# A change to a kernel

A Trainium2 kernel in raw Bass. Each change is traced through the code before it is run; then its result is given, and at the end why.

## The inputs

From the reference program:

~~~python
D_MODEL = 1024
BATCH = 1
SEQ = 256
DEPTH = 1
RWKV_HEADS = 8
RWKV_HD = 64
RWKV_W = RWKV_HEADS * RWKV_HD
DECAY_LORA = 64
ICLR_LORA = 64
VRES_LORA = 32
GATE_LORA = 128
LNX_EPS = 64e-5
SB_HEADS = 8
SB_HD = 64
SB_W = SB_HEADS * SB_HD
SB_BLOCK = 128
MEM_LEN = 256
MEM_HEADS = 4
MEM_HD = 128
MEM_W = MEM_HEADS * MEM_HD
N_BRANCH = 3
BRANCH_W = 512
D_FF = 2816
CONV_W = 3
NORM_EPS = 1e-6
RWKV_SPLITS = (RWKV_W, RWKV_W, RWKV_W, DECAY_LORA, ICLR_LORA, GATE_LORA)
RWKV_COLS = sum(RWKV_SPLITS)
IN_COLS = RWKV_COLS + 3 * SB_W + MEM_W + N_BRANCH * D_MODEL
D_MIX = D_MODEL
ATTN_HEADS = 8
ATTN_HD = 64
ATTN_W = ATTN_HEADS * ATTN_HD
MOBA_BLOCK = 256
MOBA_TOPK = 3
Q_BLOCK = 128
REC_HEADS = 4
REC_DK = 128
REC_DV = 128
REC_W = REC_HEADS * REC_DK
REC_VW = REC_HEADS * REC_DV
REC_CHUNK = 64
PEER_HEADS = 8
PEER_NKEYS = 128
PEER_N = PEER_NKEYS * PEER_NKEYS
PEER_DKEY = 256
PEER_TOPK = 16
PEER_TOKEN_BLOCK = 128
IN_COLS_2 = sum(IN_WIDTHS)
_drawn_inputs = setup_inputs
def setup_inputs(seed=0):
    out = dict(first_inputs(seed))
    for name, value in second_inputs(seed + 1).items():
        if name != "x":
            out[name + "_2"] = value
    return out
def setup_inputs(seed=0):
    import zlib
    import numpy as np
    out = dict(_drawn_inputs(seed))
    spreads = {}
    factors = {'decay_w2': 6.478,
     'iclr_a0': 4.214,
     'k_k': 29.915,
     'k_a': 2.948,
     'lnx_g': 13.854,
     'lnx_b': 30.951,
     'sb_q_norm_g': 18.298,
     'sb_k_norm_g': 15.928,
     'mem_norm_g': 8.0,
     'mem_q_norm_g': 8.0,
     'mem_k_norm_g': 8.0,
     'conv_b': 11.8,
     'rec_lb_logits_2': 3.026,
     'rec_norm_g_2': 46.088,
     'norm2_g_2': 47.09,
     'norm2_g': 4.732,
     'norm1_g_2': 2.788}
    for name, (base, spread) in spreads.items():
        noise = np.random.default_rng([zlib.crc32(name.encode()), seed]).standard_normal(out[name].shape)
        drawn = base * np.exp(spread * noise) if base else spread * noise
        out[name] = __import__('jax').numpy.asarray(drawn.astype(out[name].dtype))
    for name, factor in factors.items():
        out[name] = (out[name] * factor).astype(out[name].dtype)
    return out
~~~

## The kernel

This version passes the check below. Parts that the changes do not touch are left out, as marked.

~~~python
import numpy as np
import concourse.bass as bass
from concourse import mybir
F32 = mybir.dt.float32
U32 = mybir.dt.uint32
F32R = mybir.dt.float32r
ALU = mybir.AluOpType
ACT = mybir.ActivationFunctionType
AX = mybir.AxisListType
P = 128
T = 256
D = 1024
KT = D // P
RH, RHD = 8, 64
SH, SHD = 8, 64
MH, MHD = 4, 128
MEM = 256
FF = 2816
FT = FF // P
BH, BHD = 8, 64
GH = 4
NK, TOPK, PH = 128, 16, 8
SLOTS = 4
PAGE = 8 * P
BIG = 3.0e38
DECAY_SCALE = -float(np.exp(-0.5))
N_IN_A, N_SBV, N_MK, N_MV, N_GATE = 26, 4, 4, 4, 24
N_BR, N_OUT, N_UP, N_DOWN = 12, 8, 2 * FT, FT
N_IN2, N_TOK2, N_OUT2, N_WQ = 20, 8, 8, 16
STAGES = ["in_a", "sbv", "mk", "mv", "gate", "branch", "out", "up", "down", "in2", "tok2", "out2", "wq"]
COUNTS = [N_IN_A, N_SBV, N_MK, N_MV, N_GATE, N_BR, N_OUT, N_UP, N_DOWN, N_IN2, N_TOK2, N_OUT2, N_WQ]
PAGE0 = {s: sum(COUNTS[:i]) for i, s in enumerate(STAGES)}
N_PAGES = sum(COUNTS)
SPLIT0 = PAGE0["branch"]
TILED = [s for s in STAGES if s != "branch"]
TILES = {s: 8 if s == "down" else COUNTS[STAGES.index(s)] for s in TILED}
TILE0 = {s: sum(TILES[x] for x in TILED[:i]) for i, s in enumerate(TILED)}
OWNER = [(s, i) for s in TILED for i in range(TILES[s])]
DOWN_END = [PAGE0["down"] + (FT * (j + 1) - 1) // 8 + 1 for j in range(KT)]
VECS = [("mu", 14), ("norm1_g", 8), ("decay_w0", 4), ("iclr_a0", 4), ("k_k", 4), ("k_a", 4), ("r_k", 4),
        ("lnx_g", 4), ("lnx_b", 4), ("sb_q_g", 1), ("sb_k_g", 1), ("mem_g", 8), ("mem_q_g", 1), ("mem_k_g", 1),
        ("norm2_g", 8), ("conv_w0", 2 * FT), ("conv_w1", 2 * FT), ("conv_w2", 2 * FT), ("conv_b", 2 * FT),
        ("norm1_g_2", 8), ("lb0", 4), ("lb1", 4), ("rec_g", 4), ("norm2_g_2", 8), ("normf_g", 8)]
VCOL = {n: sum(c for _, c in VECS[:i]) for i, (n, _) in enumerate(VECS)}
N_VEC = sum(c for _, c in VECS)
LEVELS = [1, 2, 4, 8, 16, 32, 64]
C_IDENT, C_ONES, C_BLK64, C_INCL, C_STRICT, C_SUFFIX, C_LEVEL = [P * i for i in range(7)]
C_ALIBI = C_LEVEL + P * len(LEVELS)
C_IOTA = C_ALIBI + 2 * T
N_CONST = C_IOTA + TOPK
SQ = {n: i + 1 for i, n in enumerate(["kk", "bonus", "sbq", "sbk", "mq", "mk", "gn_var", "hn"])}
SUM = {n: i + 1 for i, n in enumerate(["kk", "bonus", "sbq", "sbk", "mq", "mk", "gn_mean", "gn_var", "hn"])}
ROOT = {n: i + 1 for i, n in enumerate(["kk", "sbq", "sbk", "mq", "mk", "gn_var", "hn"])}
# ... lines 54 to 71 left out
def build(nc, A):
    sems = {}
    def S(name):
        if name not in sems:
            sems[name] = nc.semaphore(name).__enter__()
        return sems[name]
    def sb(name, shape, dt=F32):
        return nc.sbuf_tensor(name, shape, dt).__enter__()[tuple(slice(None) for _ in shape)]
# ... lines 80 to 84 left out
    ARENA = 41200
    bank = [nc.psum_tensor(f"bank{i}", [P, 512], F32).__enter__() for i in range(8)]
    def room(name, size):
        space = nc.sbuf_tensor(name, [P, size], F32)
        whole = space.__enter__()
        def at(off, *shape):
            n = int(np.prod(shape))
            assert off + n <= size, (name, off, n)
            v = whole[:, off:off + n]
            if len(shape) == 2:
                v = v.rearrange("p (a b) -> p a b", b=shape[1])
            if len(shape) == 3:
                v = v.rearrange("p (a b c) -> p a b c", b=shape[1], c=shape[2])
            if len(shape) == 4:
                v = v.rearrange("p (a b c d) -> p a b c d", b=shape[1], c=shape[2], d=shape[3])
            return v
        return space, at
    space1, at = room("arena_mix", ARENA)
    def two(ap, b):
        return ap.rearrange("p (a b) -> p a b", b=b)
    def cst(c, n=P):
        return const[:, c:c + n]
    ident, ones, blk64 = cst(C_IDENT), cst(C_ONES), cst(C_BLK64)
    def many(ap, n):
        return ap.unsqueeze(1).broadcast_to([ap.shape[0], n, ap.shape[1]])
    def each(ap, n):
        return ap.unsqueeze(2).broadcast_to([ap.shape[0], ap.shape[1], n])
    def V(name, i=0):
        return vec[:, VCOL[name] + i:VCOL[name] + i + 1]
    memn = at(0, KT, T)
    proj = at(2048, N_IN_A, T)
    sbv = at(8704, 4, 2, P)
    mk = at(9728, 4, T)
    mv = at(10752, 4, 2, P)
    gates = at(11776, N_GATE, T)
    ys = at(17920, 12, T)
    W0 = 20992
    raw_r, raw_k, raw_v = proj[:, 0:4, :], proj[:, 4:8, :], proj[:, 8:12, :]
    tmp1, tmp2, tmp3 = at(W0, 4, T), at(W0 + 1024, 4, T), at(W0 + 2048, 4, T)
    logw, iclr, cc, kk = (at(W0 + 3072 + 1024 * i, 4, T) for i in range(4))
    shift_d = at(W0, 14, T)
    bT, kT, bonus, gT = (at(W0 + 7168 + 1024 * i, 4, T) for i in range(4))
    AR = at(W0 + 11264, 4, 2, 2, P)
    Vtok = at(W0 + 13312, 2, 512)
    Btok, Ktok = at(W0 + 14336, 512), at(W0 + 14848, 512)
    S1 = at(W0 + 15360, 4, 64)
    fac = at(W0 + 15616, 4, 1)
    mid = at(W0 + 15620, 8)
    lora_w = at(W0 + 15640, 2, 512)
    Y = at(W0 + 16664, 4, T)
    free = [W0 + 512 * i for i in range(14)] + [W0 + 17688, W0 + 18200] + [2048 + 512 * i for i in range(6)] \
        + [512 * i for i in range(4)] + [11776 + 8 * T + 512 * i for i in range(6)]
    MT, DD, DT, PP, CT, RB, KA, RK = ([at(free[4 * b + g], 4, P) for g in range(4)] for b in range(8))
    Gs, Us = at(W0 + 18712, 512), at(W0 + 19224, 512)
    Vtok_sq = logw
    norm_at = [(at(W0, KT, T), at(W0 + 2048, T), at(W0 + 9728, T)),
               (at(W0 + 7168, KT, T), at(W0 + 9216, T), at(W0 + 9472, T))]
    xg = at(W0 + 10240, KT, T)
    mem_raw = at(W0 + 4096, KT, T)
    zc = 3 * P
    sbz, sba, sbb = at(W0, 8, zc), at(W0 + 3072, 8, zc), at(W0 + 6144, 8, zc)
    att_z = [at(W0 + 10000 + 512 * i, 2, T) for i in range(2)]
    att_p = [at(W0 + 11024 + 512 * i, 2, T) for i in range(2)]
    att_t = [at(W0 + 12048 + 512 * i, 2, T) for i in range(2)]
    att_m = [at(W0 + 13072 + 8 * i, 2) for i in range(2)]
    att_s = [at(W0 + 13090 + 8 * i, 2) for i in range(2)]
    att_r = [at(W0 + 13110 + 8 * i, 2) for i in range(2)]
    merged = at(W0, KT, T)
    gated = at(W0 + 2048, 2, T)
    inv_at = {"sbq": at(17920, 4, T), "sbk": at(18944, 4, T), "mq": at(19968, 4, T), "mk": Y}
    space1.__exit__(None, None, None)
    w_hi, w_lo = (sb(n, [P, SLOTS, PAGE], F32R) for n in ("w_hi", "w_lo"))
    x_hi, x_lo = (sb(n, [P, KT, T], F32R) for n in ("x_hi", "x_lo"))
    YS_AT = W0 + 13400
    TYPED0 = 2 * SLOTS * PAGE + 2 * KT * T
    def typed(start, names, tiles):
        space = [nc.sbuf_tensor("under_" + names[0], [P, start - TYPED0], F32)] \
            + [nc.sbuf_tensor(n, [P, tiles, T], F32R) for n in names]
        out = [m.__enter__()[tuple(slice(None) for _ in range(d))] for m, d in zip(space, (2, 3, 3))]
        for m in reversed(space):
            m.__exit__(None, None, None)
        return out[1:]
    ys_hi, ys_lo = typed(YS_AT, ("ys_hi", "ys_lo"), 12)
    mg_hi, mg_lo = typed(YS_AT, ("mg_hi", "mg_lo"), KT)
    cat_hi, cat_lo = typed(TYPED0 + 9216, ("cat_hi", "cat_lo"), KT)
    ff_space = [nc.sbuf_tensor(n, [P, FT, T], F32R) for n in ("ff_hi", "ff_lo")]
    ff_hi, ff_lo = (m.__enter__()[:, :, :] for m in ff_space)
    space2, at2 = room("arena_ffn", 8192)
    HU, UU = 3, 6
    up_h, up_u, up_s, glu = at2(0, HU, T), at2(768, UU, T), at2(2304, 2, T), at2(2816, 2, T)
    norm_at += [(at2(3328, KT, T), at2(5376, T), at2(5632, T))]
    space2.__exit__(None, None, None)
    for m in reversed(ff_space):
        m.__exit__(None, None, None)
    _, at3 = room("arena_block2", ARENA - 2 * SLOTS * PAGE - 2 * KT * T)
    pj = at3(0, N_IN2, T)
    tok2 = at3(5120, 8, 2, P)
    cat = at3(7168, 8, T)
    bias_h = at3(9216, 8, 2 * T)
    hw = 13312
    hq, hk, hcum, hE, hQ, hK, hf = (at3(hw + 1024 * i, 4, T) for i in range(7))
    hacc = at3(hw + 7168, 2, 4, P)
    hx = at3(hw + 8192, 4, P)
    hmul = at3(hw + 8704, 8, P)
    lbv = at3(hw + 9728, 16)
    AT2 = hw + 9744
    att_z = [att_z, [at3(AT2 + 512 * i, 2, T) for i in range(2)]]
    att_p = [att_p, [at3(AT2 + 1024 + 512 * i, 2, T) for i in range(2)]]
    att_t = [att_t, [at3(AT2 + 2048 + 512 * i, 2, T) for i in range(2)]]
    att_m = [att_m, [at3(AT2 + 3072 + 2 * i, 2) for i in range(2)]]
    att_s = [att_s, [at3(AT2 + 3076 + 2 * i, 2) for i in range(2)]]
    att_r = [att_r, [at3(AT2 + 3080 + 2 * i, 2) for i in range(2)]]
    ATT = {"mem": 0, "moba": 1}
    norm_at += [(at3(20992, KT, T), at3(26140, T), at3(26396, T)), (at3(20992, KT, T), at3(23040, T), at3(23296, T)),
                (at3(20992, KT, T), at3(23040, T), at3(23296, T))]
    rtok = at3(26652, 4)
    qp = at3(0, N_WQ, T)
    subk = at3(4096, N_WQ, NK)
    scores = at3(6144, 2, N_WQ, NK)
    work = at3(10240, T)
    htok = at3(10496, 2, D)
    cand = at3(12544, T)
    top_v, top_f = at3(12800, 2, TOPK), at3(12832, 2, TOPK)
    top_i = at3(12864, 2, TOPK).bitcast(U32)
    sel_v, pos_u = at3(12896, TOPK), at3(12912, TOPK).bitcast(U32)
    place_u, place_f = at3(12928, 2, TOPK).bitcast(U32), at3(12960, 2, TOPK)
    key_f = at3(12992, 2 * TOPK)
    eqm = at3(13024, 2, TOPK, TOPK)
    soft = at3(13536, 2 * PH, TOPK)
    rsum, rinv = at3(13792, 2 * PH), at3(13808, 1)
    UVS = 8
    e_act, e_gelu = at3(13812, UVS), at3(13820, UVS)
    gate_p = at3(13828, 2, P)
    eidx = at3(14084, 2, P).bitcast(U32)
    uv = [at3(14340 + 2 * D * i, 2 * D) for i in range(UVS - 3)] + [at3(2 * D * i, 2 * D) for i in range(3)]
    yt = at3(24580, 2, D)
    junk = at3(26628, D)
    diag = at3(27652, UVS, P)
    def bank_free(eng, tile):
        if tile >= SLOTS:
            stage, i = OWNER[tile - SLOTS]
            eng.wait_ge(S(stage + "_out"), i + 1)
    def bank_of(stage, i):
        return bank[(TILE0[stage] + i) % SLOTS]
    def done(eng, ins, sem, n):
        ins.then_inc(S(sem), 1)
        eng.wait_ge(S(sem), n)
    def chain(eng, name):
        n = [0]
        def step(ins):
            n[0] += 1
            done(eng, ins, name, n[0])
        return step
    def barrier(eng, k):
        eng.drain().then_inc(S("phase_done"), 1)
        eng.wait_ge(S("phase_done"), 3 * k)
    block = nc.Block().__enter__()
    @block.sync
    def _(sp):
        for half in range(2):
            r = slice(4 * half, 4 * half + 4)
            sp.dma_start(x[:, r, :], A["xT"][:, r, :]).then_inc(S(f"x_in{half}"), 16)
        def load(slot, page, n):
            sp.dma_start(ring[:, slot, :], page).then_inc(S(f"page_in{slot}"), 16)
# ... lines 249 to 260 left out
    def _(pe):
        mm = nc.tensor.matmul
        def page_ready(page):
            if page >= SPLIT0:
                pe.wait_ge(S("lo_ready"), page - SPLIT0 + 1)
            else:
                pe.wait_ge(S(f"page_in{page % SLOTS}"), 16 * (page // SLOTS + 1))
        def products(page, hi, lo):
            slot = page % SLOTS
            if page < SPLIT0:
                return [(ring[:, slot, :], hi)]
            return [(w_hi[:, slot, :], hi), (w_hi[:, slot, :], lo), (w_lo[:, slot, :], hi)]
        def linear(stage, hi, lo=None, by_token=False, part=None, ready=None):
            first, n = part or (0, TILES[stage])
            for b in range(first, first + n):
                page = PAGE0[stage] + b
                page_ready(page)
                bank_free(pe, TILE0[stage] + b)
                out, ways = bank_of(stage, b), products(page, hi, lo)
                for tt in range(2 if by_token else 1):
                    for k in range(KT):
# ... lines 282 to 291 left out
        def down():
            for j in range(KT):
                bank_free(pe, TILE0["down"] + j)
                out = bank_of("down", j)
                for k in range(FT):
                    n = FT * j + k
# ... lines 298 to 300 left out
                    if j == 0:
                        pe.wait_ge(S("ff_split"), k + 1)
                    for n_, (w, y) in enumerate(products(page, ff_hi, ff_lo)):
                        last = mm(out[:, 0:T], w[:, at * P:(at + 1) * P], y[:, k, :], start=k == 0 and n_ == 0,
                                  stop=k == FT - 1 and n_ == 2)
                    if at == 7:
                        last.then_inc(S("page_done"), 1)
        def wide(page0, n, hi, lo=None):
            for k in range(n):
                page_ready(page0 + k)
                ways = products(page0 + k, hi, lo)
                for j in range(KT):
                    for n_, (w, y) in enumerate(ways):
                        last = mm(bank[j][:, 0:T], w[:, j * P:(j + 1) * P], y[:, k, :], start=k == 0 and n_ == 0,
                                  stop=k == n - 1 and n_ == len(ways) - 1)
                last.then_inc(S("page_done"), 1)
        def norm_sum(i):
            for k in range(KT):
                if i < 5:
                    pe.wait_ge(S(f"sq{i}"), k + 1)
                elif k == 0:
                    pe.wait_ge(S("sq5"), 1)
                last = mm(bank[4][:, 0:T], ones, norm_at[i][0][:, k, :], start=k == 0, stop=k == KT - 1)
            last.then_inc(S("norm_sum"), 1)
        def token_scale(i, b):
            for tt in range(2):
                last = nc.tensor.transpose(bank[b][:, tt * P:(tt + 1) * P], norm_at[i][2][:, tt * P:(tt + 1) * P], ident)
            last.then_inc(S("rtok_up"), 1)
        def head_sum(name, mat, src, b0, wait=True):
            if wait:
                pe.wait_ge(S("head_sq"), SQ[name])
            for j in range(2):
                last = mm(bank[b0 + j][:, :], mat, src[:, 2 * j:2 * j + 2, :], start=True, stop=True)
            last.then_inc(S("head_sum"), 1)
# ... lines 335 to 478 left out
        def att_score(name, n, hd, q, k, h):
            ft, o = h // (P // hd), (h % (P // hd)) * hd
            for tt in range(2):
                last = mm(bank[4 + h % 2][:, tt * T:(tt + 1) * T], q[o:o + hd, ft, tt * P:(tt + 1) * P], k[o:o + hd, ft, :],
                          start=True, stop=True)
            last.then_inc(S("att_s"), 1)
# ... lines 485 to 513 left out
        linear("out", mg_hi, mg_lo)
        linear("up", x_hi, x_lo, part=(0, 1), ready="x2_split")
        norm_sum(2)
        linear("up", x_hi, x_lo, part=(1, N_UP - 1))
        down()
        linear("in2", x_hi, x_lo, part=(0, 1), ready="x3_split")
# ... lines 520 to 591 left out
            def add(slot, i, start, stop):
                pe.wait_ge(S("diag_ready"), i)
                for j in range(2):
                    last = mm(y[j][:, :], diag[:, slot, :], uv[slot][:, D + j * 512:D + (j + 1) * 512], start=start, stop=stop)
                last.then_inc(S("row_used"), 1)
# ... lines 597 to 611 left out
    def _(act):
        step = chain(act, "act_step")
        A_ = nc.scalar.activation
# ... lines 615 to 620 left out
        def norm_root(i):
            act.wait_ge(S("norm_mean"), i + 1)
            A_(norm_at[i][1], norm_at[i][1], ACT.Sqrt).then_inc(S("norm_root"), 1)
        def norm_tile(i, stage, k, gain):
            act.wait_ge(S(stage + "_out"), k + 1)
            A_(x_hi[:, k, :], x[:, k, :], ACT.Identity, scale=V(gain, k)).then_inc(S(f"x{i}_hi"), 1)
            A_(norm_at[i][0][:, k, :], x[:, k, :], ACT.Square).then_inc(S(f"sq{i}"), 1)
        def take_rtok(col, b):
            act.wait_ge(S("rtok_up"), col + 1)
            A_(rtok[:, 2 * col:2 * col + 2].unsqueeze(2), two(bank[b][:, 0:T], P)[:, :, 0:1], ACT.Copy).then_inc(S("rtok_in"), 1)
        def head_root(name, dst):
            act.wait_ge(S("head_mean"), ROOT[name])
            A_(dst, dst, ACT.Sqrt).then_inc(S("head_root"), 1)
        def high(page):
            act.wait_ge(S(f"page_in{page % SLOTS}"), 16 * (page // SLOTS + 1))
            act.wait_ge(S("page_done"), page - 3)
            A_(w_hi[:, page % SLOTS, :], ring[:, page % SLOTS, :], ACT.Copy).then_inc(S("hi_ready"), 1)
        def high_ahead(page):
            if page >= SPLIT0 and page + 3 < N_PAGES:
                high(page + 3)
        def take(stage, dst, func=ACT.Copy, part=None):
            first, n = part or (0, TILES[stage])
            for b in range(first, first + n):
                page = PAGE0[stage] + b
                high_ahead(page)
                act.wait_ge(S("page_done"), page + 1)
                A_(dst[:, b, :], bank_of(stage, b)[:, 0:T], func).then_inc(S(stage + "_out"), 1)
        def flat(v):
            return v.rearrange("p a b c -> p a (b c)")
        for k in range(KT):
            if k % 4 == 0:
                act.wait_ge(S(f"x_in{k // 4}"), 16)
            A_(norm_at[0][0][:, k, :], x[:, k, :], ACT.Square).then_inc(S("sq0"), 1)
        norm_root(0)
        act.wait_ge(S("mem_in"), 16)
        for k in range(KT):
            A_(norm_at[1][0][:, k, :], mem_raw[:, k, :], ACT.Square).then_inc(S("sq1"), 1)
        norm_root(1)
        act.wait_ge(S("const_in"), 16)
# ... lines 660 to 664 left out
        for ft in range(4):
            col = (ft % 2) * T
            A_(logw[:, ft, :], bank[4 + ft // 2][:, col:col + T], ACT.Sigmoid, bias=V("decay_w0", ft))
            last = A_(iclr[:, ft, :], bank[6 + ft // 2][:, col:col + T], ACT.Sigmoid, bias=V("iclr_a0", ft))
        last.then_inc(S("lora_taken"), 1)
        take("sbv", flat(sbv))
        take("mk", mk)
        act.wait_ge(S("gate_up"), 1)
        A_(gT[:, 0:2, :], two(bank[4][:, :], T), ACT.Copy)
        A_(gT[:, 2:4, :], two(bank[5][:, :], T), ACT.Copy).then_inc(S("gate_taken"), 1)
        head_root("kk", tmp2)
        take("mv", flat(mv))
# ... lines 677 to 680 left out
        act.wait_ge(S("exp_to_used"), 1)
        A_(tmp2, cc, ACT.Exp, scale=-1.0).then_inc(S("exp_from"), 1)
        A_(tmp3, logw, ACT.Exp).then_inc(S("exp_before"), 1)
        act.wait_ge(S("fac_ready"), 1)
# ... lines 685 to 690 left out
        for tt in range(2):
            A_(Vtok[:, tt, :], bank[4 + tt][:, :], ACT.Copy)
        act.wait_ge(S("bktok"), 1)
        A_(Btok, bank[6][:, :], ACT.Copy)
        A_(Ktok, bank[7][:, :], ACT.Copy)
        barrier(act, 1)
        for G in range(4):
            act.wait_ge(S("inv_flip"), G + 1)
            A_(DD[G], two(bank[2 * G][:, :], P), ACT.Copy).then_inc(S("inv_flip_copied"), 1)
        for lv in range(6):
            for G in range(4):
                act.wait_ge(S("cd"), 4 * lv + G + 1)
                A_(PP[G], two(bank[2 * G][:, :], P), ACT.Copy).then_inc(S("cd_copied"), 1)
        for c in range(2):
            act.wait_ge(S("g_up"), c + 1)
            gp = Gs.rearrange("p (f o i) -> p f o i", o=2, i=64)
            A_(gp[:, :, 0, :], two(bank[0][:, 0:T], 64), ACT.Copy, scale=-1.0)
            A_(gp[:, :, 1, :], two(bank[4][:, 0:T], 64), ACT.Copy, scale=-1.0).then_inc(S("g_copied"), 1)
            act.wait_ge(S("u_up"), c + 1)
            A_(Us, bank[1][:, :], ACT.Copy).then_inc(S("u_copied"), 1)
            act.wait_ge(S("y_up"), c + 1)
            A_(Y[:, :, c * P:(c + 1) * P], two(bank[2][:, :], P), ACT.Copy).then_inc(S("y_copied"), 1)
        head_root("gn_var", tmp2)
        barrier(act, 2)
        for h in range(SH):
            act.wait_ge(S("sbz_up"), h + 1)
            A_(sbz[:, h, :], bank[4 + h % 4][:, 0:zc], ACT.Copy).then_inc(S("sbz_taken"), 1)
        for half in range(2):
            r = slice(4 * half, 4 * half + 4)
            act.wait_ge(S("sb_negabs"), half + 1)
            step(A_(sba[:, r, :], sba[:, r, :], ACT.Exp))
            A_(sba[:, r, :], sba[:, r, :], ACT.Ln, bias=1.0).then_inc(S("sb_log"), 1)
        take("gate", gates, ACT.Sigmoid, part=(8, 4))
        take("gate", gates, ACT.Sigmoid, part=(12, 4))
        act.wait_ge(S("sb_logit"), 1)
        A_(sba[:, :, :], sba[:, :, :], ACT.Exp).then_inc(S("sb_exp"), 1)
        take("gate", gates, ACT.Sigmoid, part=(16, 4))
        for ft in range(4):
            act.wait_ge(S("sbo_up"), 2 * ft + 2)
            last = A_(ys[:, 4 + ft, :], bank[4 + ft][:, 0:T], ACT.Copy)
        last.then_inc(S("sbo_taken"), 1)
        def att_exp(name, h):
            act.wait_ge(S("att_z"), HEAD0[name] + h + 1)
            for tt in range(2):
                last = A_(att_p[ATT[name]][h % 2][:, tt, :], att_z[ATT[name]][h % 2][:, tt, :], ACT.Exp, bias=att_m[ATT[name]][h % 2][:, tt:tt + 1],
                          accum_out=att_s[ATT[name]][h % 2][:, tt:tt + 1])
            last.then_inc(S("att_e"), 1)
        def att_take(name, hd, dst, h):
            ft, o = h // (P // hd), (h % (P // hd)) * hd
            act.wait_ge(S("att_t"), HEAD0[name] + h + 1)
            A_(att_t[ATT[name]][h % 2], two(bank[6][:, :], T), ACT.Copy).then_inc(S("att_tc"), 1)
            act.wait_ge(S("att_o"), HEAD0[name] + h + 1)
            A_(dst[o:o + hd, ft, :], bank[7][o:o + hd, 0:T], ACT.Copy).then_inc(S("att_oc"), 1)
        att_exp("mem", 0)
        take("gate", gates, ACT.Sigmoid, part=(20, 4))
        for h in range(MH):
            if h + 1 < MH:
                att_exp("mem", h + 1)
            att_take("mem", MHD, ys[:, 8:12, :], h)
        barrier(act, 3)
        for page in range(SPLIT0, SPLIT0 + 3):
            high(page)
        for page in range(PAGE0["branch"], PAGE0["out"]):
            high_ahead(page)
        for j in range(KT):
            high_ahead(PAGE0["out"] + j)
            if j:
                norm_tile(2, "out", j - 1, "norm2_g")
        norm_tile(2, "out", KT - 1, "norm2_g")
        high_ahead(PAGE0["up"])
        norm_root(2)
        def up_centre(b):
            act.wait_ge(S("up_out"), b + 1)
            if b >= UU:
                act.wait_ge(S("glu_done"), (b - UU) // 2 + 1)
            A_(up_u[:, b % UU, :], up_h[:, b % HU, :], ACT.Identity, bias=V("conv_b", b), scale=V("conv_w2", b))\
                .then_inc(S("conv_centre"), 1)
        def up_gate(p):
            act.wait_ge(S("conv_done"), 2 * p + 1)
            if p >= 2:
                act.wait_ge(S("glu_done"), p - 1)
            A_(up_s[:, p % 2, :], up_u[:, 2 * p % UU, :], ACT.Silu).then_inc(S("glu_sig"), 1)
        def up_high(p):
            act.wait_ge(S("glu_done"), p + 1)
            A_(ff_hi[:, p, :], glu[:, p % 2, :], ACT.Copy).then_inc(S("ff_high"), 1)
        for b in range(N_UP):
            if b:
                high_ahead(PAGE0["up"] + b)
            up_centre(b)
            if b % 2 and b >= 3:
                up_high((b - 3) // 2)
            if b % 2:
                up_gate((b - 1) // 2)
        high_ahead(PAGE0["down"])
        up_high(FT - 1)
        for page in range(PAGE0["down"] + 1, PAGE0["in2"]):
            high_ahead(page)
            for j in range(KT):
                if DOWN_END[j] == page - 1:
                    norm_tile(3, "down", j, "norm1_g_2")
        for j in range(KT):
            if DOWN_END[j] >= PAGE0["in2"] - 1:
                norm_tile(3, "down", j, "norm1_g_2")
        high_ahead(PAGE0["in2"])
        norm_root(3)
        for b in range(1, 12):
            high_ahead(PAGE0["in2"] + b)
        act.wait_ge(S("in2_out"), 12)
        act.wait_ge(S("lb_diff"), 1)
        A_(hE, pj[:, 4:8, :], ACT.Sigmoid)
        A_(hQ, pj[:, 0:4, :], ACT.Sigmoid)
        A_(hK, pj[:, 8:12, :], ACT.Sigmoid)
        A_(lbv[:, 4:8], lbv[:, 0:4], ACT.Sigmoid).then_inc(S("h_sig"), 1)
        for b in range(12, N_IN2):
            high_ahead(PAGE0["in2"] + b)
        take_rtok(0, 5)
        act.wait_ge(S("rtok_in"), 1)
        for i in range(N_TOK2):
            page, tt = PAGE0["tok2"] + i, i % 2
            high_ahead(page)
            act.wait_ge(S("page_done"), page + 2 - tt)
            A_(tok2[:, i - tt:i - tt + 2, tt, :], two(bank_of("tok2", i)[:, 0:2 * P], P), ACT.Copy, scale=rtok[:, tt:tt + 1])\
                .then_inc(S("tok2_out"), 1)
        act.wait_ge(S("h_f"), 1)
        A_(hE, hf, ACT.Ln).then_inc(S("h_log"), 1)
        barrier(act, 4)
        att_exp("moba", 0)
        for lv in range(9):
            if lv < 8:
                act.wait_ge(S("h_diff"), lv + 1)
                A_(hE, hE, ACT.Exp).then_inc(S("h_exp"), 1)
                if lv + 1 < BH:
                    att_exp("moba", lv + 1)
                att_take("moba", BHD, cat[:, 0:4, :], lv)
        head_root("hn", hE)
        barrier(act, 5)
        act.dma_start(subk, A["subkT"]).then_inc(S("subk_in"), 16)
        for j in range(KT):
            high_ahead(PAGE0["out2"] + j)
            if j:
                norm_tile(4, "out2", j - 1, "norm2_g_2")
        norm_tile(4, "out2", KT - 1, "norm2_g_2")
        high_ahead(PAGE0["wq"])
        norm_root(4)
        def take_wq(b):
            if b:
                high_ahead(PAGE0["wq"] + b)
            act.wait_ge(S("page_done"), PAGE0["wq"] + b + 1)
            A_(qp[:, b, :], bank_of("wq", b)[:, 0:T], ACT.Copy).then_inc(S("wq_out"), 1)
        take_wq(0)
        take_wq(1)
        take_rtok(1, 5)
        take_wq(2)
        take_wq(3)
        act.wait_ge(S("rtok_in"), 2)
        act.wait_ge(S("htok_up"), 1)
        for tt in range(2):
            for j in range(2):
                last = A_(htok[:, tt, j * 512:(j + 1) * 512], bank[4 + 2 * tt + j][:, :], ACT.Copy)
        last.then_inc(S("htok_in"), 1)
        for c in range(4):
# ... lines 852 to 854 left out
            for tt in range(2):
                act.wait_ge(S("score_up"), 2 * c + tt + 1)
                A_(scores[:, tt, 4 * c:4 * c + 4, :], two(bank[4 + (2 * c + tt) % 4][:, :], NK), ACT.Copy, scale=rtok[:, 2 + tt:3 + tt])\
                    .then_inc(S("score_taken"), 1)
        def soft_exp(j):
            act.wait_ge(S("soft_in"), j + 1)
            A_(soft[:, j, :], soft[:, j, :], ACT.Exp, accum_out=rsum[:, j:j + 1]).then_inc(S("soft_exp"), 1)
# ... lines 862 to 871 left out
        for tt in range(2):
            for j in range(2):
                last = A_(yt[:, tt, j * 512:(j + 1) * 512], bank[2 * tt + j][:, :], ACT.Copy)
        last.then_inc(S("y_tok"), 1)
        norm_root(5)
    @block.vector
    def _(dve):
        step = chain(dve, "dve_step")
        v = nc.vector
        tt_ = v.tensor_tensor
        stt = v.scalar_tensor_tensor
        ts = v.tensor_scalar
        def norm_mean(i):
            dve.wait_ge(S("norm_sum"), i + 1)
            ts(norm_at[i][1], bank[4][:, 0:T], 1.0 / D, 1e-6, ALU.mult, ALU.add).then_inc(S("norm_mean"), 1)
        def norm_inv(i):
            dve.wait_ge(S("norm_root"), i + 1)
            done(dve, v.reciprocal(norm_at[i][2], norm_at[i][1]), "norm_inv", i + 1)
        def norm_apply(i, src, gain, dst, out_sem="norm_out"):
            for k in range(KT):
                last = stt(dst[:, k, :], src[:, k, :], V(gain, k), norm_at[i][2], ALU.mult, ALU.mult)
            last.then_inc(S(out_sem), 1)
        def norm_low(i, k, gain):
            dve.wait_ge(S(f"x{i}_hi"), k + 1)
            stt(x_lo[:, k, :], x[:, k, :], V(gain, k), x_hi[:, k, :].bitcast(F32), ALU.mult, ALU.subtract)\
                .then_inc(S(f"x{i}_split"), 1)
        def take(stage, i, b, dst):
            dve.wait_ge(S("page_done"), PAGE0[stage] + b + 1)
            tt_(dst[:, b, :], bank_of(stage, b)[:, 0:T], norm_at[i][2], ALU.mult).then_inc(S(stage + "_out"), 1)
        def split(src, hi, lo):
            step(v.tensor_copy(hi, src))
            return tt_(lo, src, hi.bitcast(F32), ALU.subtract)
        def head_inv(name, src, sq, root, b0, scale, eps):
            tt_(sq, src, src, ALU.mult).then_inc(S("head_sq"), 1)
            head_mean(name, root, b0, scale, eps)
            head_recip(name, root)
        def head_mean(name, root, b0, scale, eps):
            dve.wait_ge(S("head_sum"), SUM[name])
            for j in range(2):
                last = ts(root[:, 2 * j:2 * j + 2, :], two(bank[b0 + j][:, :], T), scale, eps, ALU.mult, ALU.add)
            last.then_inc(S("head_mean"), 1)
        def head_recip(name, root):
            dve.wait_ge(S("head_root"), ROOT[name])
            step(v.reciprocal(root, root))
# ... lines 916 to 935 left out
        dve.wait_ge(S("in_a_out"), N_IN_A)
        tt_(shift_d[:, :, 1:T], proj[:, 0:14, 0:T - 1], proj[:, 0:14, 1:T], ALU.subtract)
        step(ts(shift_d[:, :, 0:1], proj[:, 0:14, 0:1], -1.0, None, ALU.mult))
        for i in list(range(12, 14)) + list(range(12)):
# ... lines 940 to 975 left out
        step(v.tensor_copy(mid.unsqueeze(2), c8[:, :, 63:64]))
        step(tt_(c8, c8, each(mid, P), ALU.subtract))
        last = tt_(logw, cc, logw, ALU.subtract)
        done(dve, last, "cum_ready", 1)
        head_mean("sbq", inv_at["sbq"], 6, 1.0 / SHD, 1e-6)
# ... lines 981 to 1052 left out
        strict8 = lambda n: many(cst(C_STRICT), n)
        for half in range(2):
            r = slice(4 * half, 4 * half + 4)
            dve.wait_ge(S("sbz_taken"), 4 * half + 4)
            stt(sba[:, r, :], sbz[:, r, :], -1.0, sbz[:, r, :], ALU.mult, ALU.min).then_inc(S("sb_negabs"), 1)
            dve.wait_ge(S("sb_log"), half + 1)
            step(stt(sbb[:, r, :], sbz[:, r, :], 0.0, sba[:, r, :], ALU.max, ALU.add))
            tt_(sbb[:, r, 0:P], sbb[:, r, 0:P], strict8(4), ALU.mult)
            tt_(sbb[:, r, T:zc], sbb[:, r, T:zc], strict8(4), ALU.mult).then_inc(S("sb_soft"), 1)
        for h in range(SH):
            dve.wait_ge(S("sbc_up"), h + 1)
            tt_(sba[:, h, :], sbz[:, h, :], bank[4 + h % 4][:, 0:zc], ALU.subtract).then_inc(S("sbc_taken"), 1)
        dve.wait_ge(S("sbc_taken"), SH)
        ts(sba[:, :, :], sba[:, :, :], 0.0, None, ALU.min).then_inc(S("sb_logit"), 1)
        dve.wait_ge(S("sb_exp"), 1)
        tt_(sba[:, :, 0:P], sba[:, :, 0:P], strict8(8), ALU.mult)
        tt_(sba[:, :, T:zc], sba[:, :, T:zc], strict8(8), ALU.mult).then_inc(S("sb_attn"), 1)
        def att_logits(name, scale, bias, h):
            z, m = att_z[ATT[name]][h % 2], att_m[ATT[name]][h % 2]
            dve.wait_ge(S("att_s"), HEAD0[name] + h + 1)
            src = two(bank[4 + h % 2][:, :], T)
            if bias is None:
                step(ts(z, src, scale, None, ALU.mult))
            else:
                step(stt(z, src, scale, two(bias[:, h, :], T), ALU.mult, ALU.add))
            step(v.reduce_max(m, z, AX.X))
            ts(m, m, -1.0, None, ALU.mult).then_inc(S("att_z"), 1)
        def att_share(name, h):
            dve.wait_ge(S("att_e"), HEAD0[name] + h + 1)
            step(v.reciprocal(att_r[ATT[name]][h % 2], att_s[ATT[name]][h % 2]))
            tt_(att_p[ATT[name]][h % 2], att_p[ATT[name]][h % 2], each(att_r[ATT[name]][h % 2], T), ALU.mult).then_inc(S("att_p"), 1)
        att_logits("mem", MHD ** -0.5, None, 0)
        for h in range(MH):
            if h + 1 < MH:
                att_logits("mem", MHD ** -0.5, None, h + 1)
            att_share("mem", h)
        barrier(dve, 3)
        for n in range(3):
            r = slice(4 * n, 4 * n + 4)
            step(v.tensor_copy(ys_hi[:, r, :], ys[:, r, :]))
            tt_(ys_lo[:, r, :], ys[:, r, :], ys_hi[:, r, :].bitcast(F32), ALU.subtract).then_inc(S("ys_split"), 1)
        for n in range(3):
            dve.wait_ge(S("page_done"), PAGE0["branch"] + 4 * (n + 1))
            for j in range(KT):
                if n == 0:
                    last = tt_(merged[:, j, :], bank[j][:, 0:T], gates[:, j, :], ALU.mult)
                else:
                    gj = gates[:, 8 * n + j, :]
                    last = tt_(gj, bank[j][:, 0:T], gj, ALU.mult)
            done(dve, last, "branch_read", n + 1)
            if n:
                last = tt_(merged, merged, gates[:, 8 * n:8 * n + 8, :], ALU.add)
            else:
                last = dve.drain()
            if n == 2:
                step(last)
                last = split(merged, mg_hi, mg_lo)
            done(dve, last, "branch_taken", n + 1)
        def add_tile(i, stage, j, gain):
            dve.wait_ge(S("page_done"), DOWN_END[j] if stage == "down" else PAGE0[stage] + j + 1)
            tt_(x[:, j, :], bank_of(stage, j)[:, 0:T], x[:, j, :], ALU.add).then_inc(S(stage + "_out"), 1)
            norm_low(i, j, gain)
        for j in range(KT):
            add_tile(2, "out", j, "norm2_g")
        norm_mean(2)
        norm_inv(2)
        def up_take(b):
            dve.wait_ge(S("page_done"), PAGE0["up"] + b + 1)
            if b >= HU:
                dve.wait_ge(S("conv_centre"), b - HU + 1)
            tt_(up_h[:, b % HU, :], bank_of("up", b)[:, 0:T], norm_at[2][2], ALU.mult).then_inc(S("up_out"), 1)
        def up_taps(b):
            u, h = up_u[:, b % UU, :], up_h[:, b % HU, :]
            dve.wait_ge(S("conv_centre"), b + 1)
            dve.wait_ge(S("up_out"), b + 1)
            stt(u[:, 1:T], h[:, 0:T - 1], V("conv_w1", b), u[:, 1:T], ALU.mult, ALU.add).then_inc(S("conv_tap"), 1)
            dve.wait_ge(S("conv_tap"), b + 1)
            stt(u[:, 2:T], h[:, 0:T - 2], V("conv_w0", b), u[:, 2:T], ALU.mult, ALU.add).then_inc(S("conv_done"), 1)
        def up_glu(p):
            dve.wait_ge(S("glu_sig"), p + 1)
            dve.wait_ge(S("conv_done"), 2 * p + 2)
            if p >= 2:
                dve.wait_ge(S("ff_split"), p - 1)
            tt_(glu[:, p % 2, :], up_s[:, p % 2, :], up_u[:, (2 * p + 1) % UU, :], ALU.mult).then_inc(S("glu_done"), 1)
        def up_low(p):
            dve.wait_ge(S("ff_high"), p + 1)
            dve.wait_ge(S("glu_done"), p + 1)
            tt_(ff_lo[:, p, :], glu[:, p % 2, :], ff_hi[:, p, :].bitcast(F32), ALU.subtract).then_inc(S("ff_split"), 1)
        for b in range(N_UP + 1):
            if b < N_UP:
                up_take(b)
            if b:
                up_taps(b - 1)
            if b >= 3 and b % 2:
                up_glu((b - 3) // 2)
            if b >= 4 and b % 2 == 0:
                up_low((b - 4) // 2)
        up_glu(FT - 1)
        up_low(FT - 1)
        for j in range(KT):
            add_tile(3, "down", j, "norm1_g_2")
        norm_mean(3)
        norm_inv(3)
        for b in range(N_IN2):
            take("in2", 3, b, pj)
            if 4 <= b < 4 + BH:
                ts(bias_h[:, b - 4, :], cst(C_ALIBI, 2 * T), 2.0 ** (-8.0 * (b - 3) / BH), None, ALU.mult)
            if b == 0:
                tt_(lbv[:, 0:4], vec[:, VCOL["lb0"]:VCOL["lb0"] + 4], vec[:, VCOL["lb1"]:VCOL["lb1"] + 4], ALU.subtract)\
                    .then_inc(S("lb_diff"), 1)
        dve.wait_ge(S("h_sig"), 1)
        step(ts(lbv[:, 8:12], lbv[:, 4:8], -1.0, 1.0, ALU.mult, ALU.add))
        for h in range(GH):
            last = ts(hf[:, h, :], hE[:, h, :], lbv[:, 8 + h:9 + h], lbv[:, 4 + h:5 + h], ALU.mult, ALU.add)
        done(dve, last, "h_f", 1)
        ts(hk, hf, -1.0, 1.0, ALU.mult, ALU.add)
        tt_(hq, hQ, pj[:, 0:4, :], ALU.mult)
        tt_(pj[:, 8:12, :], hK, pj[:, 8:12, :], ALU.mult).then_inc(S("h_sides"), 1)
        dve.wait_ge(S("h_sides"), 1)
        step(v.memset(hQ, 1.0))
        dve.wait_ge(S("h_log"), 1)
        for h in range(GH):
            last = v.tensor_tensor_scan(hcum[:, h, :], hQ[:, h, :], hE[:, h, :], 0.0, ALU.mult, ALU.add)
        step(last)
        barrier(dve, 4)
        def level_diff(lv):
            half = (LEVELS + [P])[lv - 1]
            cb = hcum.rearrange("p h (b c) -> p (h b) c", c=2 * half)
            eb = hE.rearrange("p h (b c) -> p (h b) c", c=2 * half)
            step(tt_(eb, cb, cb[:, :, half - 1:half].broadcast_to([P, cb.shape[1], 2 * half]), ALU.subtract))
            stt(hE, hE, -1.0, hE, ALU.mult, ALU.min).then_inc(S("h_diff"), 1)
        def level_add(lv):
            dve.wait_ge(S("h_pairs"), lv + 1)
            if lv == 0:
                for tt in range(2):
                    last = tt_(hacc[:, tt, :, :], two(bank[tt][:, :], P), many(ident, 4), ALU.mult)
            elif lv < 8:
                for tt in range(2):
                    last = tt_(hmul[:, 4 * tt:4 * tt + 4, :], two(bank[tt][:, :], P), many(cst(C_LEVEL + P * (lv - 1)), 4),
                               ALU.mult)
                step(last)
                for tt in range(2):
                    last = tt_(hacc[:, tt, :, :], hacc[:, tt, :, :], hmul[:, 4 * tt:4 * tt + 4, :], ALU.add)
            else:
                last = v.tensor_copy(hx, two(bank[0][:, :], P))
            done(dve, last, "h_added", lv + 1)
        att_logits("moba", BHD ** -0.5, bias_h, 0)
        for lv in range(9):
            if lv < 8:
                level_diff(lv + 1)
                if lv + 1 < BH:
                    att_logits("moba", BHD ** -0.5, bias_h, lv + 1)
                dve.wait_ge(S("h_exp"), lv + 1)
                dve.wait_ge(S("h_pairs"), lv + 1)
                tt_(hQ, hq, hE, ALU.mult)
                done(dve, tt_(hK, hk, hE, ALU.mult), "h_sides", lv + 2)
                att_share("moba", lv)
            level_add(lv)
# ... lines 1211 to 1227 left out
        def rank(j):
# ... lines 1229 to 1252 left out
            step(v.max_index(pos_u[:, 8:16], sel_v[:, 8:16], work))
            ts(soft[:, j, :], sel_v, sel_v[:, 0:1], None, ALU.subtract).then_inc(S("soft_in"), 1)
            ts(place_u[:, 0, :], pos_u, 4, None, ALU.logical_shift_right)
            step(ts(place_u[:, 1, :], pos_u, 15, None, ALU.bitwise_and))
# ... lines 1257 to 1290 left out
        step(last)
        tt_(norm_at[5][0], x, x, ALU.mult).then_inc(S("sq5"), 1)
        norm_mean(5)
        norm_inv(5)
        norm_apply(5, x, "normf_g", hn, "final_out")
    @block.gpsimd
    def _(pool):
        def low(n):
            slot = (SPLIT0 + n) % SLOTS
            pool.wait_ge(S("hi_ready"), n + 1)
            nc.gpsimd.tensor_tensor(w_lo[:, slot, :], ring[:, slot, :], w_hi[:, slot, :].bitcast(F32), ALU.subtract)\
                .then_inc(S("lo_ready"), 1)
        def gather(n):
            slot, tt, m = n % UVS, n // P, n % P
            if n % TOPK == 0:
                pool.wait_ge(S("rows_ready"), n // TOPK + 1)
            if slot >= UVS - 3 and n < UVS:
                pool.wait_ge(S("score_up"), 4 if slot == UVS - 3 else 8)
            if n >= UVS:
                pool.wait_ge(S("row_used"), n - UVS + 1)
            nc.gpsimd.indirect_dma_start(out=uv[slot], out_offset=None, in_=A["experts"],
                                         in_offset=bass.IndirectOffsetOnAxis(ap=eidx[:, tt, m:m + 1], axis=0))\
                .then_inc(S(f"row_in{slot}"), 16)
# ... lines 1314 to 1323 left out
def kernel(**inputs):
# ... lines 1325 to 1327 left out
    def feat(m):
        r, f = m.shape
        return np.ascontiguousarray(m.reshape(r, f // P, P).transpose(2, 1, 0))
    def cols(m):
        i, o = m.shape
        return m.reshape(i // P, P, o // P, P).transpose(2, 1, 0, 3).reshape(o // P, P, i)
    def rows(m):
        return m.reshape(m.shape[0] // P, P, m.shape[1])
    w_in, w_up, kv, w2 = a["w_in"][0], a["w_up"][0], a["w_mem_kv"][0], a["w_in_2"][0]
    up = cols(w_up)
    up = np.stack([up[:FT], up[FT:]], axis=1).reshape(2 * FT, P, D)
    down = cols(a["w_down"][0]).reshape(KT, P, FT, P).transpose(0, 2, 1, 3).reshape(N_DOWN, 8, P, P).transpose(0, 2, 1, 3)
    down = down.reshape(N_DOWN, P, PAGE)
    pages = np.concatenate([
        cols(w_in[:, 0:1792]), cols(w_in[:, 1792:2816]), cols(w_in[:, 3328:3840]),
        cols(w_in[:, 2816:3328]), cols(kv[:, 0:512]), cols(kv[:, 512:1024]), cols(w_in[:, 3840:6912]),
        rows(a["w_branch"][0].reshape(1536, D)), cols(a["w_out"][0]), up, down,
        cols(w2[:, 1536:2560]), cols(w2[:, 3072:3584]), cols(w2[:, 0:1024]),
        cols(w2[:, 1024:1536]), cols(w2[:, 2560:3072]), cols(a["w_out_2"][0]), cols(a["peer_wq_2"][0])], axis=0)
    assert pages.shape == (N_PAGES, P, PAGE), pages.shape
    def vcol(m):
        return m.reshape(-1, P).T
    def pairs(m):
        t = m.reshape(2, FT, P).transpose(1, 0, 2).reshape(2 * FT, P)
        return t.T
    lb = a["rec_lb_logits_2"]
    vec = np.concatenate([
        vcol(a["shift_mu"]), vcol(a["norm1_g"]), vcol(a["decay_w0"]), vcol(a["iclr_a0"]), vcol(a["k_k"]), vcol(a["k_a"]),
        vcol(a["r_k"]), vcol(a["lnx_g"]), vcol(a["lnx_b"]), vcol(np.tile(a["sb_q_norm_g"][0], 2)),
        vcol(np.tile(a["sb_k_norm_g"][0], 2)), vcol(a["mem_norm_g"]), vcol(a["mem_q_norm_g"]), vcol(a["mem_k_norm_g"]),
        vcol(a["norm2_g"]), pairs(a["conv_w"][0, 0]), pairs(a["conv_w"][0, 1]), pairs(a["conv_w"][0, 2]), pairs(a["conv_b"][0]),
        vcol(a["norm1_g_2"]), vcol(lb[0]), vcol(lb[1]), vcol(a["rec_norm_g_2"]), vcol(a["norm2_g_2"]), vcol(a["normf_g_2"])],
        axis=1)
# ... lines 1361 to 1368 left out
    for name, arr in dram.items():
        arr = np.ascontiguousarray(arr)
        arrays[f"in_{name}"] = arr
        args[name] = nc.dram_tensor(f"in_{name}", arr.shape, mybir.dt.from_np(arr.dtype), kind="ExternalInput").ap()
    args["out"] = nc.dram_tensor("out_T", (P, KT, T), F32, kind="ExternalOutput").ap()
# ... lines 1374 to 1378 left out
~~~

## The check

Each version is built for the chip and then run in the instruction-level simulator with its race detector on. The run must end, and the outputs must be finite and agree with the reference within bounds. A version can fail by a data race, a semaphore race, a deadlock, NaN or inf, wrong values, a read of memory that it has not written, or a refusal by the build. The simulator fills memory that was never written with NaN and refuses most reads of bytes that still belong to an earlier tile.

## Change 1, to the kernel above

~~~diff
--- before.py
+++ after.py
@@ -171,7 +171,10 @@
     ff_hi, ff_lo = (m.__enter__()[:, :, :] for m in ff_space)
     space2, at2 = room("arena_ffn", 8192)
     HU, UU = 3, 6
-    up_h, up_u, up_s, glu = at2(0, HU, T), at2(768, UU, T), at2(2304, 2, T), at2(2816, 2, T)
+    up_u = at2(768, UU, T)
+    up_h = [bank[5 + i][:, 0:T] for i in range(HU)]
+    up_s = [bank[5 + i][:, T:2 * T] for i in range(2)]
+    glu = [bank[7][:, T:2 * T], bank[4][:, T:2 * T]]
     norm_at += [(at2(3328, KT, T), at2(5376, T), at2(5632, T))]
     space2.__exit__(None, None, None)
     for m in reversed(ff_space):
@@ -763,16 +766,16 @@
             act.wait_ge(S("up_out"), b + 1)
             if b >= UU:
                 act.wait_ge(S("glu_done"), (b - UU) // 2 + 1)
-            A_(up_u[:, b % UU, :], up_h[:, b % HU, :], ACT.Identity, bias=V("conv_b", b), scale=V("conv_w2", b))\
+            A_(up_u[:, b % UU, :], up_h[b % HU], ACT.Identity, bias=V("conv_b", b), scale=V("conv_w2", b))\
                 .then_inc(S("conv_centre"), 1)
         def up_gate(p):
             act.wait_ge(S("conv_done"), 2 * p + 1)
             if p >= 2:
                 act.wait_ge(S("glu_done"), p - 1)
-            A_(up_s[:, p % 2, :], up_u[:, 2 * p % UU, :], ACT.Silu).then_inc(S("glu_sig"), 1)
+            A_(up_s[p % 2], up_u[:, 2 * p % UU, :], ACT.Silu).then_inc(S("glu_sig"), 1)
         def up_high(p):
             act.wait_ge(S("glu_done"), p + 1)
-            A_(ff_hi[:, p, :], glu[:, p % 2, :], ACT.Copy).then_inc(S("ff_high"), 1)
+            A_(ff_hi[:, p, :], glu[p % 2], ACT.Copy).then_inc(S("ff_high"), 1)
         for b in range(N_UP):
             if b:
                 high_ahead(PAGE0["up"] + b)
@@ -1120,9 +1123,9 @@
             dve.wait_ge(S("page_done"), PAGE0["up"] + b + 1)
             if b >= HU:
                 dve.wait_ge(S("conv_centre"), b - HU + 1)
-            tt_(up_h[:, b % HU, :], bank_of("up", b)[:, 0:T], norm_at[2][2], ALU.mult).then_inc(S("up_out"), 1)
+            tt_(up_h[b % HU], bank_of("up", b)[:, 0:T], norm_at[2][2], ALU.mult).then_inc(S("up_out"), 1)
         def up_taps(b):
-            u, h = up_u[:, b % UU, :], up_h[:, b % HU, :]
+            u, h = up_u[:, b % UU, :], up_h[b % HU]
             dve.wait_ge(S("conv_centre"), b + 1)
             dve.wait_ge(S("up_out"), b + 1)
             stt(u[:, 1:T], h[:, 0:T - 1], V("conv_w1", b), u[:, 1:T], ALU.mult, ALU.add).then_inc(S("conv_tap"), 1)
@@ -1133,11 +1136,11 @@
             dve.wait_ge(S("conv_done"), 2 * p + 2)
             if p >= 2:
                 dve.wait_ge(S("ff_split"), p - 1)
-            tt_(glu[:, p % 2, :], up_s[:, p % 2, :], up_u[:, (2 * p + 1) % UU, :], ALU.mult).then_inc(S("glu_done"), 1)
+            tt_(glu[p % 2], up_s[p % 2], up_u[:, (2 * p + 1) % UU, :], ALU.mult).then_inc(S("glu_done"), 1)
         def up_low(p):
             dve.wait_ge(S("ff_high"), p + 1)
             dve.wait_ge(S("glu_done"), p + 1)
-            tt_(ff_lo[:, p, :], glu[:, p % 2, :], ff_hi[:, p, :].bitcast(F32), ALU.subtract).then_inc(S("ff_split"), 1)
+            tt_(ff_lo[:, p, :], glu[p % 2], ff_hi[:, p, :].bitcast(F32), ALU.subtract).then_inc(S("ff_split"), 1)
         for b in range(N_UP + 1):
             if b < N_UP:
                 up_take(b)
~~~

### Trace

1. The hunks, in order.
- Allocation: `up_u` stays at `at2(768, UU, T)`. `up_h` becomes a list over banks 5, 6, 7, columns 0:256. `up_s` becomes banks 5, 6, columns 256:512. `glu` becomes bank 7 and bank 4, columns 256:512.
- ACT `up_centre`, `up_gate`, `up_high`: list indices `up_h[b % HU]`, `up_s[p % 2]`, `glu[p % 2]`.
- DVE `up_take` and `up_taps`: `up_h[b % HU]`.
- DVE `up_glu` and `up_low`: `up_s[p % 2]`, `glu[p % 2]`.
No semaphore, count or wait is altered.

2. Shapes. `bank[i]` is `[P, 512]` fp32, so `bank[5 + i][:, 0:T]` is `[128, 256]`, the shape of the old `up_h[:, i, :]`. `h[:, 0:T - 1]` and `h[:, 0:T - 2]` slice that view. `bank` is defined before the lists are built. The lists have 3, 2 and 2 entries, matching `% HU`, `% 2`, `% 2`. Nothing is out of bounds, and the SBUF room does not grow.

3. Operand legality. The Trainium skill's PSUM page allows at most one PSUM tensor input in a VectorE instruction; a second reads as zeros.
- `up_take`: `bank_of("up", b)` in PSUM, `norm_at[2][2]` in SBUF. One.
- `up_taps`: `h` in PSUM, `u` in SBUF. One.
- `up_glu`: `up_s` in PSUM, `up_u` in SBUF. One.
- `up_low`: `glu` in PSUM, `ff_hi` in SBUF. One.
PSUM outputs are fp32 from DVE or ACT. GPSIMD touches none of these names. Every operand is legal.

4. Who else uses banks 4 to 7 here? `TILE0` modulo `SLOTS` keeps `out`, `up`, `down` and `in2` outputs in banks 0..3. `wide` writes all eight banks earlier, and DVE reads them before `branch_read`. DVE program order then puts `out`, `norm_mean(2)` and `norm_inv(2)` ahead of the first `up_take`. `norm_sum(2)` writes bank 4 columns 0:T, and `norm_mean(2)` waits `norm_sum` before reading. `glu[1]` is first written by `up_glu(1)`, so PE has left bank 4. `norm_sum(3)` waits for `sq3`, whose tiles need `down_out`, which follows `up_low(21)` on DVE. PE against the new buffers is ordered at both ends.

5. Bytes and first reads. `up_take(0)` writes `up_h[0]` and increments `up_out`; `up_centre(0)` waits `up_out >= 1`. `up_gate(0)` writes `up_s[0]` and increments `glu_sig`; `up_glu(0)` waits `glu_sig >= 1`. `up_glu(0)` writes `glu[0]`; `up_high(0)` waits `glu_done >= 1`. Reuse at a middle trip: `up_take(6)` waits `conv_centre >= 4`, and `up_taps(3)`, the last DVE reader of slot 0, precedes it on DVE. For `glu`, `up_glu(2)` waits `ff_split >= 1`, after `ff_high`. At the end, `up_glu(21)` and `up_low(21)` run after the loop with `glu[1]`. Seven column ranges are disjoint, so no byte is shared that was not shared before. By bytes, no race.

6. Does sharing a bank matter? `up_h[0]` and `up_s[0]` both sit in bank 5, `up_h[1]` and `up_s[1]` in bank 6, `up_h[2]` and `glu[0]` in bank 7. The skill's PSUM page says any two different engines on one bank and quadrant at once collide, including ACT with DVE at disjoint columns. All tiles span 128 partitions, so all quadrants coincide. The old waits protect bytes; bank order must be tested separately.

7. Bank 5, first trips. ACT: `up_centre(0)`, `up_centre(1)`, `up_gate(0)`, which waits `conv_done >= 1` and writes bank 5 columns T:2T. DVE: `up_take(0)`; `up_take(1)`, `up_taps(0)`; `up_take(2)`, `up_taps(1)`; `up_take(3)`. `up_taps(1)` waits `conv_centre >= 2`, which `up_centre(1)` supplies, ahead of `up_gate(0)` on ACT. `up_take(3)` writes bank 5 columns 0:T after waiting `conv_centre >= 1` and `page_done` for `up` page 3. The first wait that implies `up_gate(0)` is `conv_centre >= 3` in `up_taps(2)`, after `up_take(3)`.

8. Could `page_done` order it instead? Page `up`+3 needs its high half from `high_ahead(PAGE0["up"])`, issued before the ACT loop. Its low half follows on GPSIMD. `bank_free` for tile `up`+3 asks for the preceding fourth tile, in `out`. None of these implies `up_gate(0)`. The ACT write and the DVE write in bank 5 stay unordered, although a page's matmuls may keep them apart in time.

9. Bank 7, middle trip. `up_glu(2)` at DVE b=7 writes `glu[0]`. ACT then runs `up_high(2)` on `glu_done >= 3`, reading bank 7. DVE goes on to b=8: `up_take(8)` writes `up_h[2]`, also bank 7, waiting `conv_centre >= 6` and the page. `up_low(2)`, which waits `ff_high >= 3`, comes after it. The page for tile 8 needs only `high(up+8)`, issued by `high_ahead(up+5)`. Another unordered pair. At p=0, `up_take(4)` is bank 6 and `up_taps(3)` bank 5, so that trip is free of it.

10. Later waits. A deadlock would need a changed wait, and none changed. Finite values depend on the same bytes as before.

11. Weighing. Operands, sizes, byte ordering and PE's use of banks 4 to 7 close. The open fault is ACT and DVE in one bank with no order between them, first at `up_gate(0)` against `up_take(3)`. It requires the check to treat bank sharing at disjoint columns as a conflict, and perhaps the two to overlap in time. The forecast is a bank conflict reported as a race, with a pass as the considerable alternative.

Verdict before the run: it fails with a data race (chance of passing: 36 in 100).

### Result

The version failed with a data race.

~~~text
PsumBankConflict: PSUM bank conflict (core 0): DVE WRITE(bank5) and the earlier Activation WRITE(bank5) both use PSUM bank 5, partitions 0-31, and nothing orders them: the earlier instruction is Activation instruction #200 and engine DVE is only synchronized with Activation instructions through #199.
Prior Instruction I-6405 : ACT Activation wait:S[conv_done]>=1 out=[dt.float32@bank5_set+256:[[512, 128], [1, 256]]] in=[dt.float32@arena_ffn_set+768:[[8192, 128], [1, 256]], 0, 1, 0] func=ActivationFunctionType.Silu  update:S[glu_sig]++1
Current Instruction I-8454 : DVE TensorTensor wait:S[conv_centre]>=1 out=[dt.float32@bank5_set:[[512, 128], [1, 256]]] in=[dt.float32@bank1_set:[[512, 128], [1, 256]], dt.float32@arena_ffn_set+5632:[[8192, 128], [1, 256]]] op=AluOpType.mult  update:S[up_out]++1
~~~

## Trying a fix

Steps 6 to 8 found it: Activation #200, writing bank5 at +256, is `up_gate(0)`, and DVE's `bank5_set` write waiting `conv_centre>=1` is `up_take(3)`, synchronized only through #199. Step 9's `up_h[2]` and `glu[0]` pair in bank 7 is the same slip. A repair must separate these buffer kinds.

~~~diff
--- before.py
+++ after.py
@@ -171,9 +171,9 @@
     ff_hi, ff_lo = (m.__enter__()[:, :, :] for m in ff_space)
     space2, at2 = room("arena_ffn", 8192)
-    HU, UU = 3, 6
+    HU, UU = 2, 6
     up_u = at2(768, UU, T)
     up_h = [bank[5 + i][:, 0:T] for i in range(HU)]
-    up_s = [bank[5 + i][:, T:2 * T] for i in range(2)]
-    glu = [bank[7][:, T:2 * T], bank[4][:, T:2 * T]]
+    up_s = [bank[7][:, T * i:T * (i + 1)] for i in range(2)]
+    glu = [bank[4][:, T * i:T * (i + 1)] for i in range(2)]
     norm_at += [(at2(3328, KT, T), at2(5376, T), at2(5632, T))]
     space2.__exit__(None, None, None)
@@ -1124,4 +1124,5 @@
             if b >= HU:
                 dve.wait_ge(S("conv_centre"), b - HU + 1)
+                dve.wait_ge(S("conv_done"), b - HU + 1)
             tt_(up_h[b % HU], bank_of("up", b)[:, 0:T], norm_at[2][2], ALU.mult).then_inc(S("up_out"), 1)
         def up_taps(b):
~~~

Two `up_h` slots use banks 5 and 6, with `up_taps(b-2)` before `up_take(b)`. Bank 7 is ordered because `up_high(p-1)` waits for `up_glu(p-1)` before `up_gate(p)`. In bank 4, `up_low(p-1)` waits for `up_high(p-1)` before `up_glu(p)`. The added `conv_done` wait counts only earlier DVE work, so it cannot deadlock. `glu[0]` now overlays `norm_sum` columns, ordered at both ends. Left-out users of banks 4 to 7 remain the main risk. Chance of passing: 88 in 100.

The patched version passed the check.

The pass confirms that the separated buffers are ordered as the check requires; the patched version was not run on a chip. The patch cures the fault and keeps all three buffer kinds in PSUM, giving up the third `up_h` slot. "A repair must separate these buffer kinds" is too strong: waits that order each pair would also meet the rule, though no such version was run. The added `conv_done` wait was not tested alone, so its need is not proven.

## Why change 1 failed

The Trainium skill's PSUM page gives the deciding rule: two engines' accesses to one bank and quadrant must be kept apart, whichever columns they use. Before the change these buffers were SBUF ranges, so only bytes needed ordering.

A chip would be harmed whenever the two accesses overlap: that page reports `PSUM_COLLISION` and mostly dropped writes for ScalarE against VectorE, disjoint columns included.

The trace in hindsight. Steps 7 and 8 decided it and hold: the first names the pair, the second rightly removes the `page_done` route.

The result settles step 11's two doubts: disjoint columns of one bank count, and the checker asks for order, whatever the timing.

Step 9's second pair also recounts correctly, though no message shows it, because the run stopped earlier. The patched version lacks it: with two `up_h` slots, bank 7 holds `up_s` and no `up_h` or `glu`.

To carry over. When buffers move from SBUF into PSUM and several share a bank, recheck for order every pair of accesses by two different engines, TensorE writes included, to one bank and quadrant, even at disjoint columns: waits that protected each buffer's own bytes need not order its neighbour in the bank.
